# Reordering the end of the first up-projection pair, new slot homes for the last two pairs' staging tiles, and later output sums for those pairs

A Trainium2 kernel in Tile, reviewed for correctness before it was run.

## The reference

~~~python
import math
import jax, jax.numpy as jnp
from jax import lax
import numpy as np
D_MODEL = 1024
BATCH = 1
SEQ = 1024
DEPTH = 1
SSD_HEADS = 16
SSD_HEAD_DIM = 64
SSD_WIDTH = SSD_HEADS * SSD_HEAD_DIM
SSD_GROUPS = 2
SSD_STATE = 128
CONV_WIDTH = 4
CHUNK = 128
CONV_CH = SSD_WIDTH + 2 * SSD_GROUPS * SSD_STATE
ATT_HEADS = 16
ATT_HEAD_DIM = 64
ATT_WIDTH = ATT_HEADS * ATT_HEAD_DIM
Q_BLOCK = 128
MIX_WIDTH = SSD_WIDTH + ATT_WIDTH
IN_SIZES = (SSD_WIDTH, CONV_CH, SSD_HEADS, ATT_WIDTH, ATT_WIDTH, ATT_WIDTH, ATT_HEADS)
IN_WIDTH = sum(IN_SIZES)
D_FF = 4 * D_MODEL
EPS = 1e-5
kernel_name = "hymba_ssd_fox_sqrelu_block"
def rmsnorm(x, w):
    xf = x.astype(jnp.float32)
    y = xf * lax.rsqrt(jnp.mean(xf * xf, axis=-1, keepdims=True) + EPS)
    return (y * w.astype(jnp.float32)).astype(x.dtype)
def causal_dwconv(u, w, b):
    out = lax.conv_general_dilated(
        u, w[:, None, :].astype(u.dtype), window_strides=(1,),
        padding=[(CONV_WIDTH - 1, 0)], dimension_numbers=("NWC", "WIO", "NWC"),
        feature_group_count=u.shape[-1])
    return out + b
def segsum(a):
    cum = jnp.cumsum(a, axis=-1)
    diff = cum[..., :, None] - cum[..., None, :]
    l = a.shape[-1]
    mask = jnp.tril(jnp.ones((l, l), dtype=bool))
    return jnp.where(mask, diff, -jnp.inf)
def ssd_chunked(xh, a, bmat, cmat):
    bsz, T = xh.shape[:2]
    nc = T // CHUNK
    r = SSD_HEADS // SSD_GROUPS
    f32 = jnp.float32
    x = xh.astype(f32).reshape(bsz, nc, CHUNK, SSD_GROUPS, r, SSD_HEAD_DIM)
    a = a.astype(f32).reshape(bsz, nc, CHUNK, SSD_GROUPS, r).transpose(0, 3, 4, 1, 2)
    B = bmat.astype(f32).reshape(bsz, nc, CHUNK, SSD_GROUPS, SSD_STATE)
    C = cmat.astype(f32).reshape(bsz, nc, CHUNK, SSD_GROUPS, SSD_STATE)
    a_cum = jnp.cumsum(a, axis=-1)
    ldec = jnp.exp(segsum(a))
    cb = jnp.einsum("bclgn,bcsgn->bcgls", C, B)
    y_diag = jnp.einsum("bcgls,bgrcls,bcsgrp->bclgrp", cb, ldec, x)
    decay_states = jnp.exp(a_cum[..., -1:] - a_cum)
    states = jnp.einsum("bclgn,bgrcl,bclgrp->bcgrpn", B, decay_states, x)
    chunk_decay = jnp.exp(a_cum[..., -1])
    def step(h, inp):
        s_c, d_c = inp
        return h * d_c[..., None, None] + s_c, h
    h0 = jnp.zeros((bsz, SSD_GROUPS, r, SSD_HEAD_DIM, SSD_STATE), f32)
    _, prev = lax.scan(step, h0, (jnp.moveaxis(states, 1, 0), jnp.moveaxis(chunk_decay, -1, 0)))
    y_off = jnp.einsum("bclgn,cbgrpn,bgrcl->bclgrp", C, prev, jnp.exp(a_cum))
    return (y_diag + y_off).reshape(bsz, T, SSD_HEADS, SSD_HEAD_DIM)
def forgetting_attention(q, k, v, log_f):
    T = q.shape[2]
    scale = 1.0 / math.sqrt(ATT_HEAD_DIM)
    c = jnp.cumsum(log_f, axis=-1)
    outs = []
    for i in range(T // Q_BLOCK):
        qs, qe = i * Q_BLOCK, (i + 1) * Q_BLOCK
        s = jnp.einsum("bhqd,bhkd->bhqk", q[:, :, qs:qe], k[:, :, :qe]).astype(jnp.float32) * scale
        s = s + (c[:, :, qs:qe, None] - c[:, :, None, :qe])
        mask = (qs + jnp.arange(Q_BLOCK))[:, None] >= jnp.arange(qe)[None, :]
        p = jax.nn.softmax(jnp.where(mask, s, -jnp.inf), axis=-1)
        outs.append(jnp.einsum("bhqk,bhkd->bhqd", p.astype(v.dtype), v[:, :, :qe]))
    return jnp.concatenate(outs, axis=2)
def hybrid_mixer(h, w_in, conv_w, conv_b, dt_bias, a_log, d_skip, ssd_norm_w, f_bias, w_out):
    bsz, T, _ = h.shape
    proj = jnp.einsum("btd,de->bte", h, w_in)
    idx = np.cumsum(IN_SIZES)[:-1].tolist()
    z, xbc, dt_raw, q, k, v, f_raw = jnp.split(proj, idx, axis=-1)
    xbc = jax.nn.silu(causal_dwconv(xbc, conv_w, conv_b))
    xs, bm, cm = jnp.split(xbc, [SSD_WIDTH, SSD_WIDTH + SSD_GROUPS * SSD_STATE], axis=-1)
    xs = xs.reshape(bsz, T, SSD_HEADS, SSD_HEAD_DIM)
    bm = bm.reshape(bsz, T, SSD_GROUPS, SSD_STATE)
    cm = cm.reshape(bsz, T, SSD_GROUPS, SSD_STATE)
    dt = jax.nn.softplus(dt_raw.astype(jnp.float32) + dt_bias.astype(jnp.float32))
    A = -jnp.exp(a_log.astype(jnp.float32))
    y = ssd_chunked(xs.astype(jnp.float32) * dt[..., None], A * dt, bm, cm)
    y = y + d_skip.astype(jnp.float32)[:, None] * xs.astype(jnp.float32)
    y = y.reshape(bsz, T, SSD_WIDTH) * jax.nn.silu(z.astype(jnp.float32))
    yg = y.reshape(bsz, T, SSD_GROUPS, SSD_WIDTH // SSD_GROUPS)
    yg = yg * lax.rsqrt(jnp.mean(yg * yg, axis=-1, keepdims=True) + EPS)
    y_ssd = (yg.reshape(bsz, T, SSD_WIDTH) * ssd_norm_w.astype(jnp.float32)).astype(h.dtype)
    heads = lambda t: t.reshape(bsz, T, ATT_HEADS, ATT_HEAD_DIM).transpose(0, 2, 1, 3)
    log_f = jax.nn.log_sigmoid(f_raw.astype(jnp.float32) + f_bias.astype(jnp.float32)).transpose(0, 2, 1)
    o = forgetting_attention(heads(q), heads(k), heads(v), log_f)
    y_att = o.transpose(0, 2, 1, 3).reshape(bsz, T, ATT_WIDTH).astype(h.dtype)
    return jnp.einsum("bte,ed->btd", jnp.concatenate([y_ssd, y_att], axis=-1), w_out)
def setup_inputs(seed: int = 0) -> dict:
    key = jax.random.key(seed)
    ks = jax.random.split(key, 16)
    f32 = jnp.float32
    L = DEPTH
    x = jax.random.normal(ks[0], (BATCH, SEQ, D_MODEL), f32)
    norm_mix_w = 1.0 + 0.01 * jax.random.normal(ks[1], (L, D_MODEL), f32)
    w_in = jax.random.normal(ks[2], (L, D_MODEL, IN_WIDTH), f32) * D_MODEL ** -0.5
    conv_w = jax.random.uniform(ks[3], (L, CONV_WIDTH, CONV_CH), f32, -1.0, 1.0) * CONV_WIDTH ** -0.5
    conv_b = 0.01 * jax.random.normal(ks[4], (L, CONV_CH), f32)
    dt0 = jnp.exp(jax.random.uniform(ks[5], (L, SSD_HEADS), f32, math.log(1e-3), math.log(1e-1)))
    dt_bias = dt0 + jnp.log(-jnp.expm1(-dt0))
    a_log = jnp.log(jax.random.uniform(ks[6], (L, SSD_HEADS), f32, 1.0, 16.0))
    d_skip = 1.0 + 0.01 * jax.random.normal(ks[7], (L, SSD_HEADS), f32)
    ssd_norm_w = 1.0 + 0.01 * jax.random.normal(ks[8], (L, SSD_WIDTH), f32)
    f_bias = jax.random.uniform(ks[9], (L, ATT_HEADS), f32, 1.0, 4.0)
    w_out = jax.random.normal(ks[10], (L, MIX_WIDTH, D_MODEL), f32) * MIX_WIDTH ** -0.5
    norm_mlp_w = 1.0 + 0.01 * jax.random.normal(ks[11], (L, D_MODEL), f32)
    w_up = jax.random.normal(ks[12], (L, D_MODEL, D_FF), f32) * D_MODEL ** -0.5
    w_down = jax.random.normal(ks[13], (L, D_FF, D_MODEL), f32) * D_FF ** -0.5
    norm_final_w = 1.0 + 0.01 * jax.random.normal(ks[14], (D_MODEL,), f32)
    return {"x": x, "norm_mix_w": norm_mix_w, "w_in": w_in, "conv_w": conv_w, "conv_b": conv_b,
            "dt_bias": dt_bias, "a_log": a_log, "d_skip": d_skip, "ssd_norm_w": ssd_norm_w,
            "f_bias": f_bias, "w_out": w_out, "norm_mlp_w": norm_mlp_w, "w_up": w_up,
            "w_down": w_down, "norm_final_w": norm_final_w}
def reference(x, norm_mix_w, w_in, conv_w, conv_b, dt_bias, a_log, d_skip, ssd_norm_w,
              f_bias, w_out, norm_mlp_w, w_up, w_down, norm_final_w):
    h = x
    for l in range(DEPTH):
        h = h + hybrid_mixer(rmsnorm(h, norm_mix_w[l]), w_in[l], conv_w[l], conv_b[l], dt_bias[l],
                             a_log[l], d_skip[l], ssd_norm_w[l], f_bias[l], w_out[l])
        u = jnp.square(jax.nn.relu(jnp.einsum("btd,df->btf", rmsnorm(h, norm_mlp_w[l]), w_up[l])))
        h = h + jnp.einsum("btf,fd->btd", u, w_down[l])
    return rmsnorm(h, norm_final_w)
_first_inputs = setup_inputs
def setup_inputs(seed=0):
    import zlib
    import numpy as np
    out = dict(_first_inputs(seed))
    spreads = {}
    factors = {'norm_mix_w': 5.512,
     'conv_b': 16.973,
     'd_skip': 64.0,
     'ssd_norm_w': 51.944,
     'norm_mlp_w': 34.227,
     'norm_final_w': 32.946}
    for name, (base, spread) in spreads.items():
        noise = np.random.default_rng([zlib.crc32(name.encode()), seed]).standard_normal(out[name].shape)
        drawn = base * np.exp(spread * noise) if base else spread * noise
        out[name] = __import__('jax').numpy.asarray(drawn.astype(out[name].dtype))
    for name, factor in factors.items():
        out[name] = (out[name] * factor).astype(out[name].dtype)
    return out
_narrow_inputs = setup_inputs
def setup_inputs(seed=0):
    out = dict(_narrow_inputs(seed))
    wider = {'d_skip': 12.0, 'ssd_norm_w': 6.1, 'norm_mlp_w': 5.48, 'norm_final_w': 6.46}
    for name, times in wider.items():
        mean = out[name].mean()
        out[name] = (mean + times * (out[name] - mean)).astype(out[name].dtype)
    return out
_drawn_inputs = setup_inputs
def setup_inputs(seed=0):
    import zlib
    import numpy as np
    out = dict(_drawn_inputs(seed))
    spreads = {}
    factors = {}
    for name, (base, spread) in spreads.items():
        noise = np.random.default_rng([zlib.crc32(name.encode()), seed]).standard_normal(out[name].shape)
        drawn = base * np.exp(spread * noise) if base else spread * noise
        out[name] = __import__('jax').numpy.asarray(drawn.astype(out[name].dtype))
    for name, factor in factors.items():
        out[name] = (out[name] * factor).astype(out[name].dtype)
    return out
~~~

## The kernel before

This version passed the check below.

Parts that the change does not touch are left out, as marked.

~~~python
from collections import deque
from contextlib import ExitStack
import concourse.bass as bass
import concourse.tile as tile
from concourse import mybir
from concourse._compat import with_exitstack
from concourse.masks import make_identity
F32 = mybir.dt.float32
F32R = mybir.dt.float32r
BF16 = mybir.dt.bfloat16
AF = mybir.ActivationFunctionType
ALU = mybir.AluOpType
AX = mybir.AxisListType
P = 128
T = 1024
D = 1024
NK = D // P
NT = T // P
SSD_W = 1024
NH = 16
HD = 64
GW = 512
GH = 8
COL_Z = 0
COL_X = 1024
COL_B = 2048
COL_C = 2304
COL_DT = 2560
COL_Q = 2576
COL_K = 3600
COL_V = 4624
COL_F = 5648
FF = 4096
NF = FF // P
EPS = 1e-5
NEG = -1e30
FLOOR = -3e38
STAG = 5
VLAG = 4
# ... lines 40 to 59 left out
):
# ... lines 61 to 66 left out
    yout = out[0]
    kept = set()
    class Ordered:
        def __init__(self, engine, key):
            self.engine, self.key = engine, key
        def __getattr__(self, op):
            call = getattr(self.engine, op)
            def run(*args, **kw):
                i = call(*args, **kw)
                if self.key in kept:
                    tc.keep_in_program_order(i)
                return i
# ... lines 79 to 83 left out
    cp = ctx.enter_context(tc.tile_pool(name="cp", bufs=1))
    mp = ctx.enter_context(tc.tile_pool(name="mp", bufs=1))
    sp = ctx.enter_context(tc.tile_pool(name="sp", bufs=2))
    dp = ctx.enter_context(tc.tile_pool(name="dp", bufs=1, space=bass.MemoryType.DRAM))
    pp = ctx.enter_context(tc.tile_pool(name="pp", bufs=1, space=bass.MemoryType.PSUM))
    BUFS = {"hT": 16, "ws": 2, "w": 6, "q": 12, "v": 4, "p": 4, "p0": 4, "t": 6, "y": 2, "vt": 1}
    PBUFS = {"d": 2, "s": 3, "t": 2, "v": 1}
    def sb(tag, shape, dt, name):
        return mp.tile(shape, dt, name=name, tag=tag, bufs=BUFS[tag])
    def small(shape, tag, name, bufs=4):
        return sp.tile(shape, F32, name=name, tag=tag, bufs=bufs)
    def ps(tag, name):
        return pp.tile([P, 512], F32, name=name, tag=tag, bufs=PBUFS[tag])
# ... lines 97 to 107 left out
    ident = cp.tile([P, P], F32, name="ident")
# ... lines 109 to 116 left out
    causal = cp.tile([P, 512], BF16, name="causal")
    ve.memset(causal[:, 0:384], 0.0)
    ve.tensor_copy(causal[:, 384:512], maskf)
    warm = cp.tile([P, 1], F32, name="warm")
    ve.memset(warm, 0.0)
    ac.activation(warm, warm, AF.Exp)
    prm = cp.tile([P, 84], F32, name="prm")
# ... lines 124 to 136 left out
    mhalf = cp.tile([P, 1], F32, name="mhalf")
# ... lines 138 to 143 left out
    def wload(src, name):
        ws = sb("ws", [P, NK, P], F32, f"ws_{name}")
        if not isinstance(src, (list, tuple)):
            src = [(src, 0, P)]
        for s, a, b in src:
            sy.dma_start(out=ws[:, :, a:b], in_=s)
        return ws
    def wsplit(ws, name, th="w", tl="w"):
        wh = sb(th, list(ws.shape), F32R, f"wh_{name}")
        wl = sb(tl, list(ws.shape), F32R, f"wl_{name}")
        m = ws.shape[1] // 2
        for ix in ((slice(None), slice(0, m)), (slice(None), slice(m, 2 * m))):
            gp.tensor_scalar(out=wh[ix], in0=ws[ix], scalar1=1.0, scalar2=1.0, op0=ALU.mult, op1=ALU.mult)
            ve.tensor_tensor(out=wl[ix], in0=ws[ix], in1=r32(wh[ix]), op=ALU.subtract)
        return wh, wl
    def wcols(w, c0, n=P):
# ... lines 160 to 202 left out
    def gates():
# ... lines 204 to 222 left out
        ve.scalar_tensor_tensor(out=s_t, in0=v_t, scalar=0.0, in1=l_t, op0=ALU.max, op1=ALU.add)
        kept.add("a")
        ac.activation(hdec[:, 0:16], hdec[:, 0:16], AF.Exp)
        kept.discard("a")
        ve.tensor_scalar_mul(hdec[:, 0:16], hdec[:, 0:16], -1.0)
        ve.tensor_tensor(out=v_t, in0=s_t, in1=row(hdec), op=ALU.mult)
        sp_t = cp.tile([P, NT, NH], F32, name="g_sp")
# ... lines 230 to 237 left out
    yT_d = dp.tile([2 * SSD_W, T], F32, name="yT_d")
    def mm(out, lhsT, rhs, start=True, stop=True):
        te.matmul(out, lhsT, rhs, start=start, stop=stop)
    def tr(out, in_, idn):
# ... lines 242 to 248 left out
    def push(prep, body):
        queue.append([list(prep) if prep else [], body])
    def after(n, fn):
        later.append([tick[0] + n, fn])
    def run_later(until):
        due = sorted((x for x in later if x[0] <= until), key=lambda x: x[0])
        later[:] = [x for x in later if x[0] > until]
        for _, fn in due:
# ... lines 257 to 296 left out
    def split_pieces(load, name, w, tag="w", tail=None):
        st = {}
        def first():
            st["s"] = load()
        def half(hf):
            src = st["s"]
            n = src.shape[-1]
            if hf == 0:
# ... lines 305 to 309 left out
            wh, wl = w[-2:]
            if hf == 0 and tail is not None:
                gp.tensor_scalar(
                    out=wh[:, :, n:], in0=tail, scalar1=1.0, scalar2=1.0, op0=ALU.mult, op1=ALU.mult
# ... lines 314 to 323 left out
            low[0].tensor_tensor(out=wl[ix], in0=src[ix], in1=r32(wh[ix]), op=ALU.subtract)
        return [first, lambda: half(0), lambda: half(1)]
    def prep_cols(src, name, w):
        return split_pieces(lambda: wload(src, name), name, w)
    def xbc_job(ct, name, res):
        w = []
        def body():
# ... lines 331 to 348 left out
            for s in (1, 2, 3):
                after(STAG * s, lambda s=s: tap(s))
            after(STAG * 3, last)
        push(prep_cols(wcols(win, COL_X + ct * P), name, w), body)
    def bc_job(g, res):
# ... lines 354 to 388 left out
    gw = sb("t", [P, NK, 32], F32, "gw")
    def z_weights(g, cb, nm0, w, gate=False):
        prep = []
        nk = 3 if gate else 4
        c0 = COL_Z + g * GW + cb * 256
        for k0 in range(0, NK, nk):
# ... lines 395 to 397 left out
            def load(rows=rows, nm=nm, m=m):
                ws = sb("p" if gate else "ws", [P, m, 256], F32, f"ws{nm}")
                sy.dma_start(out=ws, in_=wcols(rows, c0, 256))
                return ws
            prep += split_pieces(load, nm, w, "q" if gate and k0 else "w", gw[:, k0:k0 + m, :] if gate else None)
        return prep
    def z_job(g, cb, tts, z, w=None, gate=False):
        prep = None
        nk = 3 if gate else 4
# ... lines 407 to 410 left out
        def body():
            for tt in tts:
# ... lines 413 to 416 left out
                for k in range(NK):
# ... lines 418 to 420 left out
                    for a, b in ((lh, wh), (lh, wl), (ll, wh)):
                        mm(pd[:, :nw], a, b[:, k % nk, :], n == 0, n == 3 * NK - 1)
                        n += 1
                        if n % 2 == 0 and n < 3 * NK:
                            yield
                zs = z[tt // 2][:, tt % 2, cb * 256:(cb + 1) * 256]
# ... lines 427 to 437 left out
    def ssd_scan(g, res, z, nfill, pre):
# ... lines 439 to 442 left out
        def decay(c, step=0):
# ... lines 444 to 452 left out
            def times():
                ve.tensor_tensor(
                    out=e, in0=e, in1=cbm[:, c, :].unsqueeze(1).to_broadcast([P, GH, P]), op=ALU.mult
                )
            todo = [lambda i=i: heads(i, i + 2) for i in range(0, GH, 2)] + [expo, times]
            for i, fn in enumerate(todo):
                if step and i:
                    after(step * i, fn)
                else:
                    fn()
# ... lines 463 to 493 left out
        for c in range(NT):
            nm = f"{g}_{c}"
            tsl = slice(c * P, (c + 1) * P)
            if c + 1 < NT and c + 1 not in eb:
                decay(c + 1, 4)
            fill(nfill[0])
# ... lines 500 to 503 left out
            if c < NT - 1:
                pa = ps("s", f"pa{nm}")
                mm(pa, bn[:, c, :], xdec.rearrange("p h d -> p (h d)"))
                nxt = sb("t", [P, GW], F32, f"st{nm}")
                if c == 0:
                    ac.copy(nxt, pa)
# ... lines 510 to 545 left out
    def qk_job(h):
        w = []
        def body():
# ... lines 549 to 554 left out
            def done(th, pd):
# ... lines 556 to 565 left out
                def kpart():
# ... lines 567 to 569 left out
                    )
                after(STAG, kpart)
                after(STAG, lambda: dup(q2[0:64, s], q1[0:64, s]))
                after(2 * STAG, lambda: dup(k1[0:64, s], k1[64:128, s]))
            yield from proj_mm(*w, f"qk{h}", done)
            qks[h] = q1, q2, k1, k2
# ... lines 576 to 582 left out
    def v_job(pr):
        w = []
        def body():
# ... lines 586 to 591 left out
            def turn(hf):
# ... lines 593 to 602 left out
                split(0)
                after(STAG, lambda: split(1))
            n = 0
            for _ in proj_mm(*w, f"v{pr}", done):
# ... lines 607 to 609 left out
                yield
            after(VLAG, lambda: turn(1))
            vs[pr] = v2
        push(prep_cols(wcols(win, COL_V + pr * P), f"v{pr}", w), body)
    scores = {}
    part = {}
    def s_bank(h, i, b):
# ... lines 617 to 627 left out
        s = ps("s", f"s{nm}_{b}")
        mm(s[:, :w], q1[:, qs], k1[:, b0:b1], True, False)
        mm(s[:, :w], q2[0:68, qs], k2[0:68, b0:b1], False, True)
        if last:
            ve.tensor_tensor_reduce(
# ... lines 633 to 677 left out
    def pv_step(h, g, j):
# ... lines 679 to 683 left out
        ph, pl, w0 = turned.pop((h, g, j))
        mm(po[:, w0:], v[:, j, :], ph[:, w0:], j == 0, False)
        mm(po[:, w0:], v[:, j, :], pl[:, w0:], False, j == nj - 1)
        if j == nj - 1:
            ob = sb("y", [64, 512], F32, f"ob{h}_{g}")
# ... lines 689 to 696 left out
    EG = 4
    h1 = {}
    def oproj_jobs(eg, row=None):
        w = []
        prep = []
        for e in range(EG):
            ee = eg * EG + e
            def load(ee=ee):
                ws = sb("ws", [P, D], F32, f"wso{ee}")
                sy.dma_start(out=ws, in_=wout[ee * P:(ee + 1) * P, :])
                return ws
            prep += split_pieces(load, f"o{ee}", w, "hT" if eg else ("w", "w", "q", "q")[e])
        yr = {}
        yy = {}
        def yload(th, e):
            ee = eg * EG + e
            yr[th, e] = sb("ws", [P, 512], F32, f"yr{ee}_{th}")
            sy.dma_start(out=yr[th, e], in_=yT_d[ee * P:(ee + 1) * P, th * 512:(th + 1) * 512])
        def ysplit(th, e, tag):
# ... lines 716 to 731 left out
        if eg == 0:
            for e in range(2):
                prep.append(lambda e=e: yload(0, e))
            for e in range(2):
                prep.append(lambda e=e: ysplit(0, e, "v"))
                prep.append(lambda e=e: yload(0, e + 2))
        def ytag(th, e):
            if eg == 0:
# ... lines 740 to 743 left out
        def body():
            wo = [w[2 * e:2 * e + 2] for e in range(EG)]
            for th in range(2):
# ... lines 747 to 752 left out
                for ti in range(4):
# ... lines 754 to 757 left out
                    for dh in range(2):
                        pd = ps("d" if eg in (0, EG - 1) else "ds"[dh], f"po{eg}_{tt}_{dh}")
                        n = 0
                        for e in range(EG):
                            a = ys[e]
                            wh, wl = wo[e]
                            for yi, wt in ((0, wh), (0, wl), (1, wh)):
# ... lines 765 to 769 left out
                                if n < 3 * EG:
                                    yield
                        dst = h1[tt][:, dh * 512:(dh + 1) * 512]
                        ve.tensor_tensor(out=dst, in0=dst, in1=pd, op=ALU.add)
                        if row is not None:
                            row(tt, dh)
# ... lines 776 to 778 left out
    wz = [], []
    prep = [z_weights(0, 0, 0, wz[0]), z_weights(0, 1, 0, wz[1], True)]
    for piece in prep[0][0::3]:
        piece()
# ... lines 783 to 790 left out
    dskip = cp.tile([P, NH], F32, name="dskip")
    sy.dma_start(out=dskip, in_=d_skip[0].partition_broadcast(P))
    hbias = cp.tile([P, 32], F32, name="hbias")
# ... lines 794 to 797 left out
    hsgn = cp.tile([P, 32], F32, name="hsgn")
    ve.memset(hsgn[:, 0:16], 1.0)
    ve.memset(hsgn[:, 16:32], -1.0)
    hdec = cp.tile([P, 32], F32, name="hdec")
# ... lines 802 to 807 left out
    sy.dma_start(out=praw[68:76], in_=norm_mlp_w.rearrange("o (c p) -> (o c) p", p=P))
    kept.update("tvag")
    xscale(0, ve)
    xscale(1, ve)
# ... lines 812 to 823 left out
    for pr in range(4):
# ... lines 825 to 840 left out
        fill(12)
    kept.clear()
    ptr = ps("t", "ptr")
    te.transpose(ptr[:, 0:76], praw, ident[0:76, 0:76])
# ... lines 845 to 860 left out
    cum_d = dp.tile([16, T], F32, name="cum_d")
    sy.dma_start(out=cum_d, in_=cum_t[0:16])
    cq_d = dp.tile([16, 4, T], F32, name="cq_d")
    ck_d = dp.tile([16, 4, T], F32, name="ck_d")
# ... lines 865 to 882 left out
    ce_d = dp.tile([16, NT], F32, name="ce_d")
# ... lines 884 to 886 left out
    cdb = cp.tile([P, NH, NT], F32, name="cdb")
# ... lines 888 to 895 left out
    for nm in ("cum", "ecum", "dec"):
        tq[nm] = cp.tile([P, NT, NH], F32, name=f"tq_{nm}")
# ... lines 898 to 913 left out
    while "3" not in res0:
        fill(1)
    kept.add("t")
    ssd_scan(0, res0, z0, (9, 8, 7), (28,))
    xbc_job(6, "x12", res1)
# ... lines 919 to 948 left out
    own = {}
    for n, st in enumerate(steps):
        c = 2 * width(*st)
        if n + 1 < len(steps):
            c += width(*steps[n + 1])
        for u in plan.get(st, ()):
            c += s_cost(*u)
        own[st] = c
    target = sum(own[st] for st in steps if st[0] == 3) / 12 + 3072
    debt = 0.0
    tp_step(*steps[0])
    for n, st in enumerate(steps):
        h, g, j = st
        if g == 0 and j == 0:
            if h + 2 < NH:
                qk_job(h + 2)
# ... lines 965 to 969 left out
        if n + 1 < len(steps):
            tp_step(*steps[n + 1])
        debt += max(0.0, target - own[st])
        units = plan.get(st, ())
        total = int(debt / 512)
        debt -= 512 * total
        seq = [("s", u) for u in units]
        if j == 4 * g + 3:
            seq = [("v", st)] + seq + [None]
        else:
            seq = seq + [("v", st)]
        parts = len(seq)
        for k, unit in enumerate(seq):
            fill(total * (k + 1) // parts - total * k // parts)
            if unit is not None:
                (s_bank if unit[0] == "s" else pv_step)(*unit[1])
    kept.discard("t")
    drain()
    for eg in range(1, EG - 1):
        oproj_jobs(eg)
    h1_d = dp.tile([T, D], F32, name="h1_d")
    HK = NK // 2
# ... lines 992 to 1000 left out
    def norm_row(tt, dh):
        if tt < NT - 1 and dh == 0:
            return
        if tt not in nts:
            nts[tt] = sb("ws" if tt in (4, 5) else "p", [P, D], F32, f"hn{tt}")
            sq_ss[tt] = small([P, 2], "ss3", f"ss_m{tt}", 8)
        nt, ss = nts[tt], sq_ss[tt]
# ... lines 1008 to 1024 left out
    cc, ta = {}, {}
    def left(j):
        k, i = j // 2, j % 2
        kk = k + HK * i
# ... lines 1029 to 1039 left out
        if hf == 0:
            p22[k] = ps("sssv"[k], f"nt_r{k + HK}")
        for ti in range(2):
            c0 = (k % 2) * 256 + ti * P
            tr(p12[k // 2, hf][:, c0:c0 + P], nts[4 + 2 * hf + ti][:, k * P:(k + 1) * P], ident)
        for ti in range(2):
            c0 = hf * 256 + ti * P
            kk = k + HK
            tr(p22[k][:, c0:c0 + P], nts[4 + 2 * hf + ti][:, kk * P:(kk + 1) * P], ident)
    def right_sums(k, hf):
        sl = slice(hf * 256, (hf + 1) * 256)
        src = p12[k // 2, hf][:, (k % 2) * 256:(k % 2) * 256 + 256]
        if hf == 0:
            ta[k] = sb("q", [P, 2, 512], F32, f"ta{k}")
        ve.scalar_tensor_tensor(
            out=ta[k][:, 0, sl], in0=src, scalar=mlpw(k), in1=cc[k][:, 0, sl], op0=ALU.mult, op1=ALU.subtract
        )
        ac.activation(cc[k][:, 0, sl], src, AF.Copy, scale=mlpw(k))
        ve.scalar_tensor_tensor(
            out=ta[k][:, 1, sl], in0=p22[k][:, sl], scalar=mlpw(k + HK), in1=ta[k][:, 0, sl],
            op0=ALU.mult, op1=ALU.subtract,
        )
    NPAIR = NF // 2
    U = [P, 2, HK, P]
    uraw, uop = {}, {}
    def up_load(p):
        uraw[p] = []
        for hf in range(2):
            ws = sb("v", [P, HK, 2 * P], F32, f"ws_up{p}_{hf}")
            sy.dma_start(out=ws, in_=wcols(wup[hf * 512:(hf + 1) * 512], p * 2 * P, 2 * P))
            uraw[p].append(ws)
        k1, k2 = uraw[p]
        uop[p] = {"a11": k1[:, :, 0:P], "a12": k2[:, :, 0:P], "a22": k2[:, :, P:]}
    def up_add(p, m, thrift=0):
        k1, k2 = uraw[p]
        a11, a21, a12, a22 = k1[:, :, 0:P], k1[:, :, P:], k2[:, :, 0:P], k2[:, :, P:]
        ops = uop[p]
        def add(m, x, y, op, by, into=None):
            ops[m] = sb("p0", [P, HK, P], F32, f"us_{m}_{p}") if into is None else into
            by.tensor_tensor(out=ops[m], in0=x, in1=y, op=op)
        if m == "s1" and thrift == 1:
            add("s1", a21, a22, ALU.add, gp)
        elif m == "s2":
            add("s1", a21, a22, ALU.add, gp)
            add("s2", ops["s1"], a11, ALU.subtract, gp, ops["s1"] if thrift == 1 else None)
        elif m == "s3":
            add("s3", a11, a21, ALU.subtract, gp)
        elif m == "s4":
            add("s4", a12, ops["s2"], ALU.subtract, gp if thrift else ve, ops["s2"] if thrift else None)
    def up_parts(p, m):
        o = sb("w", U, F32R, f"uo_{m}_{p}")
        parts(o, uop[p][m], ve)
        uop[p][m + "o"] = o
    def up_split(p, m, thrift=0):
        up_add(p, m, thrift)
        up_parts(p, m)
    def up_mm(bank, p, m, b, first):
        o = uop[p][m + "o"]
        n = 0
        for k in range(HK):
            g = gq[b][k]
            for x, y in ((0, 0), (0, 1), (1, 0)):
                n += 1
                te.matmul(
                    bank, o[:, x, k, :], g[:, y, :], start=first and n == 1, stop=n == 3 * HK,
                    skip_group_check=True,
                )
    uc_d = [dp.tile([P, 4, 7, P], F32, name=f"uc_d{p}") for p in range(NPAIR)]
    UM = ("a11", "s1", "s3", "s2", "a12", "s4", "a22")
    def v3(ap):
        return ap.rearrange("p (i t) -> p i t", t=P)
    class Up:
        def __init__(self, p, tags="dst", by_ve=False):
            self.p, self.tags, self.by_ve = p, tags, by_ve
            self.bank, self.st = {}, {}
            self.u3 = None
        def prod(self, c, m, b):
            first = c not in self.bank
            if first:
                self.bank[c] = ps(self.tags["abc".index(c)], f"pu_{c}{self.p}")
            up_mm(self.bank[c], self.p, m, b, first)
            return self.bank[c]
        def view(self, m):
            n = UM.index(m)
            j = n // 2
            if j not in self.st:
                self.st[j] = sb(("p", "p", "ws")[(3 * self.p + j) % 3], [P, 4, 2, P], F32, f"uc{self.p}_{j}")
            return self.st[j][:, :, n % 2, :]
        def tmp(self, nm):
            return sb("t", [P, 512], F32, f"u{nm}_{self.p}")
        def act(self, v):
            if self.by_ve:
                ve.scalar_tensor_tensor(out=v, in0=v, scalar=0.0, in1=v, op0=ALU.max, op1=ALU.mult)
            else:
                ac.activation(v, v, AF.Relu)
                ac.activation(v, v, AF.Square)
        def m1(self):
            self.prod("a", "a11", "b11")
        def r1(self):
            self.t1 = sb(("y", "y", "vt")[self.p % 3], [P, 512], F32, f"ut1_{self.p}")
            ac.copy(self.t1, self.bank["a"])
        def m2(self):
            self.prod("a", "a12", "b21")
        def r2(self):
            v = self.view("a11")
            ac.activation(v, v3(self.bank["a"]), AF.Relu)
            ac.activation(v, v, AF.Square)
        def m6(self):
            self.prod("b", "s2", "t2")
        def r6(self):
            self.u2 = self.tmp("u2")
            ve.tensor_tensor(out=self.u2, in0=self.bank["b"], in1=self.t1, op=ALU.add)
        def third(self, bank):
            if self.u3 is None:
                self.u3 = self.tmp("u3")
                ve.tensor_tensor(out=self.u3, in0=bank, in1=self.t1, op=ALU.add)
            else:
                ve.tensor_tensor(out=self.u3, in0=bank, in1=self.u3, op=ALU.add)
                self.act(self.u3)
        def m7(self):
            self.prod("b", "s3", "t3")
        def r7(self):
            self.third(self.bank["b"])
        def m5(self):
            self.prod("c", "s1", "t1")
        def r5(self):
            self.third(self.bank["c"])
        def m4(self):
            self.prod("b", "a22", "t4")
        def r4(self):
            v = self.view("a12")
            ve.tensor_tensor(out=v, in0=v3(self.bank["b"]), in1=v3(self.t1), op=ALU.add)
            self.act(v)
        def m3(self):
            self.prod("c", "s4", "b22")
        def r3(self):
            u2 = self.u2
            ve.tensor_tensor(out=u2, in0=self.bank["c"], in1=u2, op=ALU.add)
            self.act(u2)
        def sums(self, by=gp):
            a21, a22, view = v3(self.u2), v3(self.u3), self.view
            by.tensor_tensor(out=view("s3"), in0=view("a11"), in1=a21, op=ALU.subtract)
            by.tensor_tensor(out=view("s1"), in0=a21, in1=a22, op=ALU.add)
            by.tensor_tensor(out=view("s2"), in0=view("s1"), in1=view("a11"), op=ALU.subtract)
            by.tensor_tensor(out=view("s4"), in0=view("a12"), in1=view("s2"), op=ALU.subtract)
            d = uc_d[self.p]
            for j in range(3):
                sy.dma_start(out=d[:, :, 2 * j:2 * j + 2, :], in_=self.st[j])
            sy.dma_start(out=d[:, :, 6, :], in_=a22)
        def step(self, n):
            getattr(self, f"m{n}")()
            getattr(self, f"r{n}")()
            if n == 3:
                self.sums()
    OP = {1: "a11", 2: "a12", 6: "s2", 7: "s3", 5: "s1", 4: "a22", 3: "s4"}
    def row(tt, dh):
        norm_row(tt, dh)
        if dh == 1 and tt == 3:
            kept.add("g")
            for p in range(2):
                up_load(p)
            for j in range(2 * HK):
                after(24 + 5 * j, lambda j=j: left(j))
            for p in range(2):
                after(25, lambda p=p: up_add(p, "s2", 1))
                after(50, lambda p=p: up_add(p, "s3", 1))
            for n, m in enumerate(("a11", "a12", "s2")):
                for p in range(2):
                    after(34 + 18 * n + 9 * p, lambda p=p, m=m: up_parts(p, m))
            for k in (0, 2):
                after(76 + 4 * k, lambda k=k: [fn(i, 0) for fn in (right_turn, right_sums) for i in (k, k + 1)])
    oproj_jobs(EG - 1, row)
    fill(2 * (EG - 2) * NT * 3 * EG + NT * 3 * EG)
    kept.add("t")
    drain()
    kept.update("tvag")
    u0, u1 = pair = [Up(p, "dts") for p in range(2)]
    tb = {}
    def hi(m, k, src):
        ac.copy(gtile(m, k)[:, 0], src)
    def lo(m, k, src, by=ve):
        o = gq[m][k]
        by.tensor_tensor(out=o[:, 1], in0=src, in1=r32(o[:, 0]), op=ALU.subtract)
    def hi2(k):
        hi("t2", k, ta[k][:, 1, :])
    def lo2(k):
        lo("t2", k, ta[k][:, 1, :])
    def hi1(k):
        hi("t1", k, ta[k][:, 0, :])
    def lo1(k):
        lo("t1", k, ta[k][:, 0, :])
    def sum3(k):
        tb[k] = sb("t", [P, 512], F32, f"tb{k}")
        ve.scalar_tensor_tensor(
            out=tb[k], in0=p22[k], scalar=mlpw(k + HK), in1=cc[k][:, 0, :], op0=ALU.mult, op1=ALU.subtract
        )
        hi("t3", k, tb[k])
    def lo3(k):
        lo("t3", k, tb[k])
    def sum4(k):
        gp.tensor_tensor(out=cc[k][:, 1, :], in0=cc[k][:, 1, :], in1=ta[k][:, 1, :], op=ALU.subtract)
    def hi22(k):
        ac.activation(gtile("b22", k)[:, 0, :], p22[k], AF.Copy, scale=mlpw(k + HK))
    def lo22(k):
        o = gq["b22"][k]
        ve.scalar_tensor_tensor(
            out=o[:, 1, :], in0=p22[k], scalar=mlpw(k + HK), in1=r32(o[:, 0, :]),
            op0=ALU.mult, op1=ALU.subtract,
        )
    u0.m1()
    u0.r1()
    u1.m1()
    up_parts(0, "s3")
    u1.r1()
    up_parts(1, "s3")
    for k in range(HK):
        right_turn(k, 1)
    u0.m2()
    u1.m2()
    right_sums(0, 1)
    hi2(0)
    for k in range(1, HK):
        right_sums(k, 1)
        hi2(k)
        lo2(k - 1)
    u0.r2()
    sum3(0)
    lo2(3)
    u0.m6()
    u1.m6()
    sum3(1)
    lo3(0)
    for k in range(HK):
        sum4(k)
    sum3(2)
    lo3(1)
    u0.r6()
    u1.r2()
    sum3(3)
    lo3(2)
    lo3(3)
    u0.m7()
    hi1(0)
    hi1(1)
    u1.r6()
    u1.m7()
    for p in range(2):
        up_add(p, "s1", 1)
    lo1(0)
    hi22(0)
    lo1(1)
    hi22(1)
    lo22(0)
    lo22(1)
    hi1(2)
    up_parts(0, "s1")
    hi1(3)
    lo1(2)
    lo1(3)
    up_parts(1, "s1")
    u0.m5()
    u1.m5()
    for k in range(HK):
        hi("t4", k, cc[k][:, 1, :])
        lo("t4", k, cc[k][:, 1, :], gp)
    u0.r7()
    u1.r7()
    up_parts(0, "a22")
    u0.r5()
    up_parts(1, "a22")
    u1.r5()
    for p in range(2):
        up_add(p, "s4", 1)
    hi22(2)
    lo22(2)
    hi22(3)
    lo22(3)
    u0.m4()
    u1.m4()
    up_parts(0, "s4")
    u0.r4()
    up_parts(1, "s4")
    u1.r4()
    u0.m3()
    u1.m3()
    kept.clear()
    kept.update("tg")
    u0.r3()
    u1.r3()
    for p in range(2, NPAIR - 2):
        up_load(p)
        u = Up(p)
        for n in (1, 6, 2, 7, 5, 4, 3):
            up_split(p, OP[n])
            u.step(n)
            if p == 2 and n in (6, 4):
                (u0 if n == 6 else u1).sums()
        kept.clear()
    tails = [Up(NPAIR - 2), Up(NPAIR - 1, by_ve=True)]
    for u in tails:
        up_load(u.p)
    for n in (1, 2, 6, 5, 7, 4, 3):
        for u in tails:
            if n == 2:
                up_add(u.p, "s2", 2)
            if OP[n][0] == "a" or n == 5:
                up_parts(u.p, OP[n])
            elif n == 6:
                up_parts(u.p, "s2")
                up_add(u.p, "s4", 2)
            elif n == 7:
                up_split(u.p, "s3", 2)
            else:
                up_parts(u.p, "s4")
        for u in tails:
            getattr(u, f"m{n}")()
            getattr(u, f"r{n}")()
    CP = 2
    NCH = NPAIR // CP
    draw, dop, us_in = {}, {}, {}
    acc = {}
    wring = ["hT"] * 14 + ["w"] * 6 + ["ws"] * 2
    uring = ["q"] * 8 + ["p"] * 2
    nd, nu = [0], [0]
    def down_load(p):
        draw[p] = []
        for f in range(2):
            ws = sb("v", [P, D], F32, f"wsd{p}_{f}")
            sy.dma_start(out=ws, in_=wdown[(2 * p + f) * P:(2 * p + f + 1) * P, :])
            draw[p].append(ws)
    def down_split(p):
        f1, f2 = draw[p]
        b11, b12, b21, b22 = f1[:, 0:512], f1[:, 512:], f2[:, 0:512], f2[:, 512:]
        src = {"b11": b11, "b21": b21, "b22": b22}
        def add(m, x, y, op):
            src[m] = sb("t", [P, 512], F32, f"ds_{m}_{p}")
            gp.tensor_tensor(out=src[m], in0=x, in1=y, op=op)
        def out(m):
            o = sb(wring[nd[0] % len(wring)], [P, 2, 512], F32R, f"do_{m}_{p}")
            nd[0] += 1
            if p == 0:
                parts(o, src[m], ve)
            else:
                hb = ps("v" if p < CP else "s", f"hb_{m}_{p}")
                ac.copy(hb.bitcast(F32R), src[m])
                ac.copy(o[:, 0], src[m])
                ve.tensor_tensor(out=o[:, 1], in0=src[m], in1=hb, op=ALU.subtract)
            dop[p, m] = o
        out("b11")
        add("t1", b12, b11, ALU.subtract)
        out("t1")
        add("t3", b22, b12, ALU.subtract)
        out("t3")
        add("t2", b22, src["t1"], ALU.subtract)
        out("t2")
        out("b21")
        out("b22")
        add("t4", b21, src["t2"], ALU.subtract)
        out("t4")
    def down_in(c, i):
        for a, b in ((0, 4), (4, 7)):
            for p in range(c * CP, (c + 1) * CP):
                o = sb(uring[nu[0] % len(uring)], [P, 2, b - a, P], F32R, f"ui{p}_{i}_{a}")
                nu[0] += 1
                sy.dma_start(out=r32(o[:, 1]), in_=uc_d[p][:, i, a:b])
                ac.copy(o[:, 0], r32(o[:, 1]))
                gp.tensor_tensor(out=o[:, 1], in0=r32(o[:, 1]), in1=r32(o[:, 0]), op=ALU.subtract)
                us_in[p, i, a // 4] = o
    def down_mm(c, i):
        last = c == NCH - 1
        def prod(bank, m, b, first):
            j = UM.index(m)
            n, total = 0, 3 * CP
            for p in range(c * CP, (c + 1) * CP):
                w = dop[p, b]
                u = us_in[p, i, j // 4]
                for x, y in ((0, 0), (0, 1), (1, 0)):
                    n += 1
                    te.matmul(
                        bank, u[:, x, j % 4, :], w[:, y, :], start=first and n == 1,
                        stop=n == total, skip_group_check=True,
                    )
        def read(bank, dst):
            ve.tensor_tensor(out=dst, in0=dst, in1=bank, op=ALU.add)
        h11, h12 = h1[i][:, 0:512], h1[i][:, 512:]
        h21, h22 = h1[i + 4][:, 0:512], h1[i + 4][:, 512:]
        nm = f"{c}_{i}"
        ba = ps("d", f"pn_a{nm}")
        prod(ba, "a11", "b11", True)
        read(ba, h11)
        bb = ps("t" if c or i else "s", f"pn_b{nm}")
        prod(bb, "s1", "t1", True)
        read(bb, h22)
        bc = ps("d", f"pn_c{nm}")
        prod(bc, "s3", "t3", True)
        read(bc, h22)
        prod(ba, "s2", "t2", False)
        if c == 0:
            acc[i] = sb("p0", [P, 512], F32, f"acc{i}")
            ac.copy(acc[i], ba)
        elif not last:
            read(ba, acc[i])
        if c == NCH - 2:
            for dst in (h22, h12, h21):
                gp.tensor_tensor(out=dst, in0=dst, in1=acc[i], op=ALU.add)
        if last:
            for dst in (h22, h12, h21):
                read(ba, dst)
        bd = ps("v", f"pn_d{nm}")
        prod(bd, "a12", "b21", True)
        read(bd, h11)
        prod(bb, "s4", "b22", False)
        read(bb, h12)
        if last:
            final(i)
        prod(bc, "a22", "t4", False)
        read(bc, h21)
        if last:
            final(i + 4)
    def final(tt):
        sq = sb("hT", [P, D], F32, f"fsq{tt}")
        ss = small([P, 2], "ss2", f"ss_f{tt}")
        for hf in (1, 0) if tt >= 4 else (0, 1):
            sl = slice(hf * 512, (hf + 1) * 512)
            ac.activation(sq[:, sl], h1[tt][:, sl], AF.Square, accum_out=ss[:, hf:hf + 1])
        gp.tensor_tensor(out=ss[:, 0:1], in0=ss[:, 0:1], in1=ss[:, 1:2], op=ALU.add)
        rs = rstd_of(ss[:, 0:1], D, f"f{tt}")
        for hf in range(2):
            sl = slice(hf * 512, (hf + 1) * 512)
            if hf == 0 or tt == NT - 1:
                ve.scalar_tensor_tensor(
                    out=sq[:, sl], in0=h1[tt][:, sl], scalar=rs, in1=wfb[:, sl], op0=ALU.mult, op1=ALU.mult
                )
            else:
                ac.activation(sq[:, sl], h1[tt][:, sl], AF.Copy, scale=rs)
                gp.tensor_tensor(out=sq[:, sl], in0=sq[:, sl], in1=wfb[:, sl], op=ALU.mult)
            (sy, ac)[hf if tt == NT - 1 else 0].dma_start(out=yout[tt * P:(tt + 1) * P, sl], in_=sq[:, sl])
    for p in range(CP):
        down_load(p)
        down_split(p)
    h1 = {}
    for i in range(4):
        if i < 2:
            down_in(0, i)
        if i == 2:
            for u in tails:
                u.sums(ve)
        for tt in (i, i + 4):
            h1[tt] = sb(("hT", "q", "q", "p")[i], [P, D], F32, f"h1b_{tt}")
            sy.dma_start(out=h1[tt], in_=h1_d[tt * P:(tt + 1) * P, :])
    wfb = None
    slots = [(c, i) for c in range(NCH) for i in range(4)]
    for n, (c, i) in enumerate(slots):
        if c + 1 < NCH and i % 2 == 0:
            down_load((c + 1) * CP + i // 2)
        if wfb is None and c == NCH - 1:
            wfb = sb("v", [P, D], F32, "wfb")
            sy.dma_start(out=wfb, in_=norm_final_w.partition_broadcast(P))
        down_mm(c, i)
        if n + 2 < len(slots):
            down_in(*slots[n + 2])
        if c + 1 < NCH and i % 2 == 1:
            down_split((c + 1) * CP + i // 2)
_INS = [
    "x", "norm_mix_w", "w_in", "conv_w", "conv_b", "dt_bias", "a_log", "d_skip", "ssd_norm_w",
    "f_bias", "w_out", "norm_mlp_w", "w_up", "w_down", "norm_final_w",
]
_OUTS = [((1, 1024, 1024), "float32")]
def kernel(**inputs):
    import numpy as _np
    import concourse.bacc as _bacc
    import concourse.tile as _tile
    from concourse import mybir as _mybir
    from concourse.bass_utils import run_bass_kernel_spmd as _run
    nc = _bacc.Bacc("TRN2", target_bir_lowering=False, num_devices=1)
    arrays, args = {}, []
    for name in _INS:
        a = _np.ascontiguousarray(inputs[name])
        arrays[f"in_{name}_dram"] = a
        args.append(
            nc.dram_tensor(f"in_{name}_dram", a.shape, _mybir.dt.from_np(a.dtype), kind="ExternalInput").ap()
        )
    for i, (shape, dtype) in enumerate(_OUTS):
        dt = _mybir.dt.from_np(_np.dtype(dtype))
        args.append(nc.dram_tensor(f"out_{i}_dram", shape, dt, kind="ExternalOutput").ap())
    with _tile.TileContext(nc) as tc:
        tile_hymba_block(tc, *args)
    r = _run(nc, [arrays], core_ids=[0])
    got = tuple(r.results[0][f"out_{i}_dram"] for i in range(len(_OUTS)))
    return got[0]
~~~

## The change

The change tightens the squared-ReLU MLP's Strassen-style up-projection and its hand-over to the down-projection. In the first pair, the `a22` splits and `s4` sums move ahead of the `t4` work, the matmuls `m4`/`m3` are interleaved with the reads, and `u0.sums` goes to the Vector engine at once. The last two pairs put their staging tiles in `p`, `q` and `ws` through a new `homes` argument. Their `sums` then run behind the first two down-projection steps, with the sync queue held in program order over that stretch.

~~~diff
--- before.py
+++ after.py
@@ -1108,10 +1108,10 @@
     UM = ("a11", "s1", "s3", "s2", "a12", "s4", "a22")
     def v3(ap):
         return ap.rearrange("p (i t) -> p i t", t=P)
     class Up:
-        def __init__(self, p, tags="dst", by_ve=False):
-            self.p, self.tags, self.by_ve = p, tags, by_ve
+        def __init__(self, p, tags="dst", by_ve=False, homes=("p", "p", "ws")):
+            self.p, self.tags, self.by_ve, self.homes = p, tags, by_ve, homes
             self.bank, self.st = {}, {}
             self.u3 = None
         def prod(self, c, m, b):
             first = c not in self.bank
@@ -1122,9 +1122,9 @@
         def view(self, m):
             n = UM.index(m)
             j = n // 2
             if j not in self.st:
-                self.st[j] = sb(("p", "p", "ws")[(3 * self.p + j) % 3], [P, 4, 2, P], F32, f"uc{self.p}_{j}")
+                self.st[j] = sb(self.homes[j], [P, 4, 2, P], F32, f"uc{self.p}_{j}")
             return self.st[j][:, :, n % 2, :]
         def tmp(self, nm):
             return sb("t", [P, 512], F32, f"u{nm}_{self.p}")
         def act(self, v):
@@ -1198,9 +1198,9 @@
             kept.add("g")
             for p in range(2):
                 up_load(p)
             for j in range(2 * HK):
-                after(24 + 5 * j, lambda j=j: left(j))
+                after(22 + 6 * j, lambda j=j: left(j))
             for p in range(2):
                 after(25, lambda p=p: up_add(p, "s2", 1))
                 after(50, lambda p=p: up_add(p, "s3", 1))
             for n, m in enumerate(("a11", "a12", "s2")):
@@ -1298,45 +1298,47 @@
     lo1(3)
     up_parts(1, "s1")
     u0.m5()
     u1.m5()
+    up_parts(0, "a22")
+    up_parts(1, "a22")
+    for p in range(2):
+        up_add(p, "s4", 1)
+    u0.r7()
+    u1.r7()
     for k in range(HK):
         hi("t4", k, cc[k][:, 1, :])
         lo("t4", k, cc[k][:, 1, :], gp)
-    u0.r7()
-    u1.r7()
-    up_parts(0, "a22")
     u0.r5()
-    up_parts(1, "a22")
+    u0.m4()
     u1.r5()
-    for p in range(2):
-        up_add(p, "s4", 1)
     hi22(2)
     lo22(2)
     hi22(3)
     lo22(3)
-    u0.m4()
-    u1.m4()
     up_parts(0, "s4")
     u0.r4()
+    u1.m4()
+    u0.m3()
     up_parts(1, "s4")
     u1.r4()
-    u0.m3()
     u1.m3()
     kept.clear()
     kept.update("tg")
     u0.r3()
+    u0.sums(ve)
     u1.r3()
     for p in range(2, NPAIR - 2):
         up_load(p)
         u = Up(p)
         for n in (1, 6, 2, 7, 5, 4, 3):
             up_split(p, OP[n])
             u.step(n)
-            if p == 2 and n in (6, 4):
-                (u0 if n == 6 else u1).sums()
+            if p == 2 and n == 7:
+                u1.sums()
         kept.clear()
-    tails = [Up(NPAIR - 2), Up(NPAIR - 1, by_ve=True)]
+    kept.add("s")
+    tails = [Up(NPAIR - 2, homes=("p", "q", "p")), Up(NPAIR - 1, by_ve=True, homes=("ws", "q", "ws"))]
     for u in tails:
         up_load(u.p)
     for n in (1, 2, 6, 5, 7, 4, 3):
         for u in tails:
@@ -1480,11 +1482,8 @@
     h1 = {}
     for i in range(4):
         if i < 2:
             down_in(0, i)
-        if i == 2:
-            for u in tails:
-                u.sums(ve)
         for tt in (i, i + 4):
             h1[tt] = sb(("hT", "q", "q", "p")[i], [P, D], F32, f"h1b_{tt}")
             sy.dma_start(out=h1[tt], in_=h1_d[tt * P:(tt + 1) * P, :])
     wfb = None
@@ -1495,10 +1494,14 @@
         if wfb is None and c == NCH - 1:
             wfb = sb("v", [P, D], F32, "wfb")
             sy.dma_start(out=wfb, in_=norm_final_w.partition_broadcast(P))
         down_mm(c, i)
+        if n < 2:
+            tails[n].sums(ve)
         if n + 2 < len(slots):
             down_in(*slots[n + 2])
+        if n == 4:
+            kept.discard("s")
         if c + 1 < NCH and i % 2 == 1:
             down_split((c + 1) * CP + i // 2)
 _INS = [
     "x", "norm_mix_w", "w_in", "conv_w", "conv_b", "dt_bias", "a_log", "d_skip", "ssd_norm_w",
~~~

## The check

The check is the build for the chip, then a run in the instruction-level simulator with its race detector on. The run must end, and the outputs must be finite and agree with the reference within bounds. The ways it can end:

A. it passes
B. a data race: two accesses to the same memory (SBUF, PSUM or DRAM) that nothing orders, a PSUM bank conflict among them
C. a semaphore race: a wait that different increments can meet, or an increment or clear that is not ordered with a wait and can change what the wait sees
D. deadlock or hang: instructions wait on each other for ever, whether the build finds the cycle, the simulator stops, or the run times out
E. NaN or inf turns up in an output or on the way
F. wrong values: finite, but they differ from the reference by more than the check allows
G. a read of memory that was never written or still holds another tile's data, or an access out of bounds
H. the build refuses the kernel: no space, an operand or instruction that the hardware rules do not allow, or a check of the builder such as low-precision accumulation
I. the chip stops the program with an error

## The review, before the run

The main risk is a slot deadlock. Four engines are kept in program order around `u0`/`u1`, and the tails now hold slots into the down phase. The test is to walk the code in order and count live tiles at every first write. If that always fits, in-order engines cannot lock.

**First pair, `w` (6 slots).** Six tiles `a11`, `a12`, `s2` for both pairs come first. `s3` follows the two `m1`, and `s1` follows the two `m2`. `up_parts(0, "a22")` and `up_parts(1, "a22")` now stand after `u1.m5()`, so all earlier operands are dead. At `up_parts(0, "s4")` only `a22` of pair 1 is live. Safe.

**PSUM accumulation.** Bank b takes `m6`, `m7`, `m4`; bank c takes `m5`, `m3`. The Trainium skill's PSUM page says a matmul without the first flag adds where the written bit is set, so each partial read must precede the next product.
- `u0.r7()`/`u1.r7()` precede both `m4`.
- `u0.r5()` precedes `u0.m3()`, and `u1.r5()` precedes `u1.m3()`.
- `third` still sees `r7` before `r5`.

The tensor order remains `m5 m5 m4 m4 m3 m3`.

**Operands.** `m4` follows the whole `t4` loop and the `a22` parts. `m3` follows `lo22(3)` and its own `s4` parts. The `s4` sum overwrites the `s2` tile, whose split was made long before. The `gtile` calls keep their relative order (`t4` 0..3, then `b22` 2 and 3), so `hT`/`q` hand-over is unchanged.

**`left` timing.** Ticks are now 22 to 64. The fill count implies 12 ticks per half row, so `norm_row(6, 1)`, which needs a `p` slot from the earlier rows, comes at about 72. `right_turn` begins at 76. The margin is 8 ticks and the order is intact.

**`u0.sums(ve)` and `u1.sums()`.** Both follow their `r3`. At `u1`'s middle staging tile the live `p` tiles are `u1`'s first, pair 2's first and the new one: 3 of 4. `ws` holds `u0` and `u1`; both are sent out before pair 2's `r4`. Both sums come earlier than before, so `t` pressure falls.

**Default homes.** `(3 * self.p + j) % 3` is simply `j`, so pairs 0 to 13 are unchanged. All these tiles are 4 KiB per partition, so no tag grows.

**Tails into down phase.**
- `p` (4): pair 14 holds 2, `h1b_3`/`h1b_7` take 2. `down_in(0, 2)` wants two more, but stands after `tails[0].sums(ve)`.
- `ws` (2): pair 15 holds both. The first `do_` tile there is number 20, in `down_split(2)`, after `tails[1].sums(ve)`.
- `q` (12): two `down_in` calls take 8 and `h1b` takes 4. `down_mm(0, 0)` ends four uses before pair 14's `s3`/`s2` tile needs one. At pair 15's tile: 4 + 2 + 1 = 7.
- `t` (6): the tails hold 4. `down_split` needs at most 2 at once, because `t3` is dead when `t2` is written and `t1` is dead when `t4` is.
- `hT`: 14 + 2 = 16.

**Sync order.** `kept.add("s")` puts loads, `h1b` reads, pair 14's stores, `down_in(0, 2)`, pair 15's stores and `down_in(0, 3)` in code order. None waits for a later transfer. If the hidden wrapper has no key "s", the line does nothing.

**DRAM.** `uc_d[14]` and `uc_d[15]` are written at n = 0 and 1 and read from n = 26 on, for chunk 7. No staging half is stored unwritten: `sums` fills `s1`, `s3`, `s2`, `s4` before its transfers.

**Numerics.** Only one pair's sums change engine; the arithmetic is the same.

Least trusted: the tail slot hand-over in `p`, `q` and `ws`, which runs exactly full in `p`, `ws` and `q`, and the hidden body of `left`.

A 0.88, B 0.02, C 0.01, D 0.05, E 0.005, F 0.015, G 0.01, H 0.01, I 0.00
Forecast: A

## The result

The version passed the check.

## An earlier try

An earlier version of this change deadlocked:

~~~text
DeadlockException: Deadlock detected!
Tile ui1_2_0_13181 (needed by I-13182, InstDMACopy from kernel.py::75) is waiting for a slot of tag 'p' of pool 'mp' (bufs=4); all of that tag's slots are held by h1b_3_13106, h1b_7_13108, uc15_0_12794, ui0_2_0_13177.
If the tiles on a line above must be live at the same time, raise bufs= for their tag or give some of them another tag.
  line 1528, in kernel: with _tile.TileContext(nc) as tc:
~~~

From that version to this one:

~~~diff
--- before.py
+++ after.py
@@ -1103,33 +1103,33 @@
                 te.matmul(
                     bank, o[:, x, k, :], g[:, y, :], start=first and n == 1, stop=n == 3 * HK,
                     skip_group_check=True,
                 )
     uc_d = [dp.tile([P, 4, 7, P], F32, name=f"uc_d{p}") for p in range(NPAIR)]
     UM = ("a11", "s1", "s3", "s2", "a12", "s4", "a22")
     def v3(ap):
         return ap.rearrange("p (i t) -> p i t", t=P)
     class Up:
-        def __init__(self, p, tags="dst", by_ve=False, sums_in="p"):
-            self.p, self.tags, self.by_ve, self.sums_in = p, tags, by_ve, sums_in
+        def __init__(self, p, tags="dst", by_ve=False, homes=("p", "p", "ws")):
+            self.p, self.tags, self.by_ve, self.homes = p, tags, by_ve, homes
             self.bank, self.st = {}, {}
             self.u3 = None
         def prod(self, c, m, b):
             first = c not in self.bank
             if first:
                 self.bank[c] = ps(self.tags["abc".index(c)], f"pu_{c}{self.p}")
             up_mm(self.bank[c], self.p, m, b, first)
             return self.bank[c]
         def view(self, m):
             n = UM.index(m)
             j = n // 2
             if j not in self.st:
-                self.st[j] = sb(("p", self.sums_in, "ws")[j], [P, 4, 2, P], F32, f"uc{self.p}_{j}")
+                self.st[j] = sb(self.homes[j], [P, 4, 2, P], F32, f"uc{self.p}_{j}")
             return self.st[j][:, :, n % 2, :]
         def tmp(self, nm):
             return sb("t", [P, 512], F32, f"u{nm}_{self.p}")
         def act(self, v):
             if self.by_ve:
                 ve.scalar_tensor_tensor(out=v, in0=v, scalar=0.0, in1=v, op0=ALU.max, op1=ALU.mult)
             else:
                 ac.activation(v, v, AF.Relu)
                 ac.activation(v, v, AF.Square)
@@ -1331,19 +1331,19 @@
         up_load(p)
         u = Up(p)
         for n in (1, 6, 2, 7, 5, 4, 3):
             up_split(p, OP[n])
             u.step(n)
             if p == 2 and n == 7:
                 u1.sums()
         kept.clear()
     kept.add("s")
-    tails = [Up(NPAIR - 2, sums_in="q"), Up(NPAIR - 1, by_ve=True, sums_in="q")]
+    tails = [Up(NPAIR - 2, homes=("p", "q", "p")), Up(NPAIR - 1, by_ve=True, homes=("ws", "q", "ws"))]
     for u in tails:
         up_load(u.p)
     for n in (1, 2, 6, 5, 7, 4, 3):
         for u in tails:
             if n == 2:
                 up_add(u.p, "s2", 2)
             if OP[n][0] == "a" or n == 5:
                 up_parts(u.p, OP[n])
             elif n == 6:
~~~

## Which parts matter

Each of these was run through the same check:

- the change without its part at lines 1126 to 1202 (from `self.st[j] = sb(("p", "p", "ws")[(3 * self.p + j) % 3], [P, 4, 2, P], `) of the kernel before: deadlocked ("DeadlockException: Deadlock detected! / Tile uc14_1_13168 (needed by I-13169, InstTensorTensor from kernel.py::75) is waiting for a slot of tag 'p' of pool 'mp' (bufs=4); all of that tag's slots are held by h1b_3_13106, h1b_7_13108, uc14_0_12779, uc15_0_12794. / Tile do_t4_2_13310 (needed by I-13313, InstTensorCopy from kernel.py::75) is waiting for a slot of tag 'ws' of pool 'mp' (bufs=2); all of that tag's slots are held by uc14_2_12928, uc15_2_12944.")
- the change without its part at lines 1302 to 1312 (from `for k in range(HK):`) of the kernel before: gave wrong values ("output 0 (1, 1024, 1024): relative error 2.120e-01 (under 2e-2 is asked for); farthest at (0, 349, 990): -96.79996490478516 for -30.2708797454834")

## Why

**Tail staging tiles in `p` and `ws`.** This is the riskiest place, and two failed runs decide it. `p` has 4 slots. `h1b_3` and `h1b_7` take two of them in the `h1b` loop and stay live through the down phase, because `read` keeps adding into them. `uring` has eight `q` and then two `p`, so the ninth and tenth tiles, `ui0_2_0` and `ui1_2_0`, want `p`. They come from `down_in(0, 2)`, called at n = 0.

With `homes=("p", "q", "p")`, pair 14 holds the other two slots. `tails[n].sums(ve)` at n = 0 stands before `down_in(*slots[n + 2])` and frees both. Pair 15 holds both `ws` slots instead. `wring` first gives `ws` to its 21st tile, `do_t4_2`. That tile is written in `down_split(2)` at the end of n = 1, after `tails[1].sums(ve)`.

The earlier try gave both pairs `p`, `q`, `ws`:
- In code order, `uc15_0`, `h1b_3` and `h1b_7` are written first, then `ui0_2_0`, and then the waiter `ui1_2_0`.
- Pair 14's sums had freed only one `p` slot.
- The next release, `uc15_0`, comes with pair 15's stores at n = 1, behind the waiter. `kept.add("s")` keeps the sync transfers in code order, so the stores could not pass it.

`ui0_2_0` could not go either, since `down_mm(0, 2)` needs both tiles.

Without lines 1126 to 1202 the old `p`, `p`, `ws` lookup returns:
- The holders `uc14_0`, `uc15_0`, `h1b_3`, `h1b_7` are all written before the waiter `uc14_1`.
- `uc14_1` is the output of the first operation in `sums`. That operation also reads `view("a11")` in `uc14_0`, so `uc14_0` cannot be freed first.
- `uc15_0` must wait for pair 15's sums, whose own `uc15_1` comes after `uc14_1` in the same tag.
- `do_t4_2` is stuck as a consequence, behind `uc14_2` and `uc15_2`.

In the kernel before, the sums ran at `if i == 2:`, ahead of `h1b_3`, so the same homes fitted.

**`q`.** At n = 0 eight `ui` tiles and four `h1b` tiles fill all 12 slots. `down_mm(0, 0)` uses the four for row 0 for the last time just before pair 14's `q` tile is needed. With `sums` before `down_mm` that tile would have no free slot in a count in code order (not run; `kept` then holds "s" alone, so the Vector work might still be scheduled behind `down_mm(0, 0)`).

**First pair.** Bank b collects `m6`, `m7`, `m4`, and `r6`, `r7`, `r4` read the partial sums. `u0.r7()` and `u1.r7()` stand before `u0.m4()`. On bank c, each `r5` stands before the matching `m3`. An `m4` ahead of its `r7` would put a foreign product into `u3` (not run).

Without lines 1302 to 1312 the values were wrong, with relative error 2.120e-01. The cause can be counted. The new `u0.m4()` belongs to that part, while the removal of the old one lies below it and stayed applied. `u0.r4()` then read bank b without the `a22`·`t4` product. That run shows a missing call, not a wrong order.

**Not settled.** The new `left` ticks were taken out only together with the homes lookup, so no run tests them alone. No run takes out `kept.add("s")`, `u0.sums(ve)` or the moved `u1.sums()`.

## On a chip

No chip run is shown, and the check does not measure whether the reordering saves time. The Trainium skill's PSUM page says that when one group's first-matmul flag clears another group's written bits, the numbers are wrong with no error and only a comparison against a reference catches it. A comparison with the reference would also be the test of the partial-sum reads on a chip.

## The review in hindsight

The forecast was right, and the deciding step was the slot count in code order: "pair 14 holds 2, `h1b_3`/`h1b_7` take 2. `down_in(0, 2)` wants two more, but stands after `tails[0].sums(ve)`." Both deadlocks turn on these `p` slots. The `ws` line, "number 20, in `down_split(2)`", names the tile that the ablated run reports, `do_t4_2`.

The review left open whether the sync wrapper has the key "s". The tool message goes part of the way: the `InstDMACopy` comes from kernel.py::75, which counts out as `i = call(*args, **kw)` in `Ordered`. So `sy` is wrapped, though its key is not printed.

Two small gaps remain. The closing list of tags that run full names `p`, `ws` and `q`, but its own counts also fill `t` (4 + 2 of 6) and `hT` (16 of 16). The tick margin for `left` rests in part on the body of `left`, most of which is left out; the passing run shows that the new ticks work, not how wide the margin is.

## What to carry to other kernels

When a call that frees tiles is moved later, list every tile of the same tags first written between the old place and the new one, and count slots at each first write in code order. If a queue is held in program order, check that no transfer waiting for a slot stands ahead of the transfer that frees it. When operations on an accumulating bank are reordered, check that each product is still issued exactly once and that each partial read stands before the next product into that bank.
